# A change to a kernel

A Trainium2 kernel in Tile. Each change is traced through the code before it is run; then its result is given, and at the end why.

## The inputs

From the reference program:

~~~python
D_MODEL = 1024
BATCH = 1
SEQ = 1024
DEPTH = 1
GRID_W = 64
CTX_LEN = 256
N_MIXERS = 2
CONV_WIDTH = 3
GLA_HEADS = 4
GLA_DK_TOT = D_MODEL // 2
GLA_DV_TOT = D_MODEL
GLA_DK = GLA_DK_TOT // GLA_HEADS
GLA_DV = GLA_DV_TOT // GLA_HEADS
GLA_GATE_RANK = 16
GLA_TAU = 16.0
GLA_CHUNK = 64
D_FF = -(-8 * D_MODEL // (3 * 256)) * 256
N_ADA = 6
EPS = 1e-6
kernel_name = "hybrid_conv_gla_diffusion_trunk"
_drawn_inputs = setup_inputs
def setup_inputs(seed: int = 0) -> dict:
    key = jax.random.key(seed)
    ks = jax.random.split(key, 24)
    n_conv = (DEPTH + N_MIXERS - 1) // N_MIXERS
    n_gla = DEPTH // N_MIXERS
    nrm = lambda k, shape, s: jax.random.normal(k, shape, jnp.float32) * s
    d = D_MODEL
    return {
        "x": nrm(ks[0], (BATCH, SEQ, d), 1.0),
        "c": nrm(ks[1], (BATCH, d), 1.0),
        "ctx": nrm(ks[2], (BATCH, CTX_LEN, d), 1.0),
        "c_ctx": nrm(ks[3], (d,), 1.0),
        "ada_w": nrm(ks[4], (DEPTH, d, N_ADA * d), 0.5 * d ** -0.5),
        "ada_b": nrm(ks[5], (DEPTH, N_ADA * d), 0.01),
        "norm1_g": 1.0 + nrm(ks[6], (DEPTH, d), 0.02),
        "norm2_g": 1.0 + nrm(ks[7], (DEPTH, d), 0.02),
        "conv_w_in": nrm(ks[8], (n_conv, d, 3 * d), d ** -0.5),
        "conv_w": nrm(ks[9], (n_conv, CONV_WIDTH, d), CONV_WIDTH ** -0.5),
        "conv_w_out": nrm(ks[10], (n_conv, d, d), d ** -0.5),
        "gla_w_in": nrm(ks[11], (n_gla, d, 2 * GLA_DK_TOT + 2 * GLA_DV_TOT), d ** -0.5),
        "gla_b_r": nrm(ks[12], (n_gla, GLA_DV_TOT), 0.01),
        "gla_w_a1": nrm(ks[13], (n_gla, 2, d, GLA_GATE_RANK), d ** -0.5),
        "gla_w_a2": nrm(ks[14], (n_gla, 2, GLA_GATE_RANK, GLA_DK_TOT), GLA_GATE_RANK ** -0.5),
        "gla_b_a": nrm(ks[15], (n_gla, 2, GLA_DK_TOT), 0.01),
        "gla_norm_g": 1.0 + nrm(ks[16], (n_gla, GLA_DV), 0.02),
        "gla_w_out": nrm(ks[17], (n_gla, GLA_DV_TOT, d), GLA_DV_TOT ** -0.5),
        "ffn_w_in": nrm(ks[18], (DEPTH, d, 2 * D_FF), d ** -0.5),
        "ffn_w_out": nrm(ks[19], (DEPTH, D_FF, d), D_FF ** -0.5),
        "final_g": 1.0 + nrm(ks[20], (d,), 0.02),
    }
def setup_inputs(seed=0):
    import zlib
    import numpy as np
    out = dict(_drawn_inputs(seed))
    spreads = {}
    factors = {'ada_b': 3.418, 'norm1_g': 4.455, 'norm2_g': 34.029, 'final_g': 8.688}
    for name, (base, spread) in spreads.items():
        noise = np.random.default_rng([zlib.crc32(name.encode()), seed]).standard_normal(out[name].shape)
        drawn = base * np.exp(spread * noise) if base else spread * noise
        out[name] = __import__('jax').numpy.asarray(drawn.astype(out[name].dtype))
    for name, factor in factors.items():
        out[name] = (out[name] * factor).astype(out[name].dtype)
    return out
~~~

## The kernel

This version passes the check below. Parts that the changes do not touch are left out, as marked.

~~~python
import itertools
from contextlib import ExitStack, nullcontext
import concourse.bass as bass
import concourse.tile as tile
from concourse import mybir
from concourse.masks import make_identity
from concourse._compat import with_exitstack
F32 = mybir.dt.float32
F32R = mybir.dt.float32r
AF = mybir.ActivationFunctionType
ALU = mybir.AluOpType
ENG = mybir.EngineType
P = 128
H = 512
GRID_W = 64
EPS = 1e-6
TERMS = ((0, 0), (0, 1), (1, 0))
@with_exitstack
def trunk_kernel(ctx: ExitStack, tc: tile.TileContext, x, c, ada_w, ada_b, norm1_g, norm2_g,
# ... lines 20 to 22 left out
    T, D = x.shape
    KD = D // P
    KH = KD // 2
    NT = T // P
    TH = H // P
    FF = ffn_w_out.shape[1]
    NF = FF // P
    FH = NF // 2
# ... lines 31 to 34 left out
    sb = ctx.enter_context(tc.tile_pool(name="sb", bufs=1))
    dram = ctx.enter_context(tc.tile_pool(name="dram", bufs=1, space=bass.MemoryType.DRAM))
    psp = ctx.enter_context(tc.tile_pool(name="psp", bufs=8, space=bass.MemoryType.PSUM))
    def f(ap):
        return ap.bitcast(F32)
    def t_s(name, shape, dt=F32):
        return sb.tile(shape, dt, name=name, tag="s", bufs=32)
    def t_sr(name, shape):
        return t_s(name, shape, F32R)
    def t_wop(name, shape):
        return sb.tile(shape, F32R, name=name, tag="wop", bufs=8)
    def t_wraw(name, shape):
        return sb.tile(shape, F32, name=name, tag="wraw", bufs=5)
    def t4(name, shape=None):
        return sb.tile(shape or [P, D], F32, name=name, tag="t4", bufs=3)
    def t2(name, shape=None):
        return sb.tile(shape or [P, H], F32, name=name, tag="t2", bufs=6)
    def tiny(name):
        return sb.tile([P, 1], F32, name=name, tag="tiny", bufs=8)
    def bank(name):
        return psp.tile([P, H], F32, name=name, tag="ps")
    def sub(o, a, b):
        return nc.vector.tensor_tensor(o, a, b, op=ALU.subtract)
    def add(o, a, b):
        return nc.vector.tensor_tensor(o, a, b, op=ALU.add)
    def mul(o, a, b):
        return nc.vector.tensor_tensor(o, a, b, op=ALU.mult)
    def split(hi, lo, raw):
        nc.scalar.copy(hi, raw)
        sub(lo, raw, f(hi))
# ... lines 65 to 82 left out
        ps = bank(f"{name}_ps")
# ... lines 84 to 94 left out
        for _ in range(n):
# ... lines 96 to 112 left out
        ps = bank("cols_ps")
# ... lines 114 to 158 left out
    class AdaRow:
# ... lines 160 to 173 left out
        def sums(self, n):
# ... lines 175 to 177 left out
            elif n == 2:
                acc = self.acc = t2(f"{self.name}_acc", [P, self.nj, self.w]) if self.paired else r0
                add(acc, r0, r1)
                low, high = slice(0, P // 2), slice(P // 2, P)
# ... lines 182 to 245 left out
    QUARTER = {(0, 0): "11", (0, 1): "12", (1, 0): "21", (1, 1): "22"}
    A = {}
    def a_tiles(name, kp):
        A[name, kp] = [t_sr(f"A{name}{s}{kp}", [P, 2, H]) for s in "hl"]
        return A[name, kp]
    def operand(name, kp, raw):
        split(*a_tiles(name, kp), raw)
# ... lines 253 to 278 left out
    def h_of(k, h):
        hi, lo = A[QUARTER[h, k // KH], k % KH // 2]
        return hi[:, k % 2, :], lo[:, k % 2, :]
    def modulate1(k, h, vector=False):
        o, by, plus = xT[h][k // 2][:, k % 2, :], scale1[:, k:k + 1], shift1[:, k:k + 1]
# ... lines 284 to 289 left out
    def modulate1_both(k, raw=None):
        o, by, plus = xT[0][k // 2][:, k % 2, :], scale1[:, k:k + 1], shift1[:, k:k + 1]
        nc.scalar.activation(h_of(k, 0)[0], o, AF.Identity, scale=by, bias=plus)
        nc.vector.tensor_scalar(o if raw is None else raw, o, by, plus, op0=ALU.mult, op1=ALU.add)
    def low1(k, h):
        hi, lo = h_of(k, h)
# ... lines 296 to 300 left out
    for kp in range(2):
# ... lines 302 to 316 left out
    def term0(k, pair, terms=range(3)):
        if pair not in xbank:
            xbank[pair] = bank("x%d_%d" % pair)
        for i in terms:
            wi, hi = TERMS[i]
# ... lines 322 to 334 left out
        (i, j), ps = pair, xbank.pop(pair)
# ... lines 336 to 346 left out
    class First:
# ... lines 348 to 353 left out
        def weights(self, half):
            self.w = [t_wop("wf%s%d_%d_%d" % ((s, half) + self.pair), [P, KH, P]) for s in "hl"]
            split(*self.w, self.raw[:, half * KH:(half + 1) * KH, :])
        def products(self, half):
            if half == 0:
                xbank[self.pair] = bank("x%d_%d" % self.pair)
            for k in range(KH):
                for i, (wi, hi) in enumerate(TERMS):
                    nc.tensor.matmul(xbank[self.pair], lhsT=self.w[wi][:, k, :], rhs=h_of(half * KH + k, 0)[hi],
                                     start=(half == 0 and k == 0 and i == 0), stop=(half == 1 and k == KH - 1 and i == 2),
                                     skip_group_check=True)
            if half == 0:
                save_p1(self.pair, t2("p1_%d_%d" % self.pair))
            else:
                first_done(self.pair)
    vd = dram.tile([KD, P, T], F32, name="vd")
    class Mixes:
        PLAN = (("P5", "S1"), ("P6", "S2"), ("P7", "S3"), ("P4", "22"), ("P3", "S4"))
        SUMS = {"P5": ("11", "12", "11"), "P6": ("11", "22", "11"), "P7": ("12", "22", "12"), "P4": ("21", "21", "11")}
# ... lines 373 to 386 left out
        def sum(self, pname):
            b = self.raw
            if pname in self.SUMS:
                o, x, y = self.SUMS[pname]
                sub(b[o], b[x], b[y])
        def split(self, pname):
            w = self.w[pname] = [t_wop(f"B{pname}{s}_m{self.n}", [P, KH, 2 * P]) for s in "hl"]
            split(*w, self.raw[self.SUMS[pname][0] if pname in self.SUMS else "22"])
        def product(self, q, a):
# ... lines 396 to 398 left out
            for k in range(KH):
                for n, (wi, hi) in enumerate(TERMS):
                    nc.tensor.matmul(self.ps[a], lhsT=self.w[pname][wi][:, k, a * P:(a + 1) * P],
                                     rhs=A[aname, k // 2][hi][:, k % 2, :],
                                     start=(q == 0 and k == 0 and n == 0), stop=(k == KH - 1 and n == 2),
                                     skip_group_check=q > 0)
        def after(self, q, a):
            (i, j), ps = self.pairs[a], self.ps[a]
            if q == 0:
                if a == 0:
                    self.z5 = [None] * 2
                self.z5[a] = t2(f"z5_{self.n}_{a}")
                nc.scalar.copy(self.z5[a], ps)
                nc.scalar.copy(ps, self.p1[:, a])
                if j == 2:
                    for n in range(2):
                        mixed[i, n] = t_s(f"u{i}_{n}", [P, 2, H])
                    nc.sync.dma_start(mixed[i, 0][:, 0, :], aside[len(PAIRS) + i])
            elif q == 1:
                add(self.p1[:, a], ps, self.z5[a])
            elif q == 2:
# ... lines 420 to 422 left out
                else:
                    add(self.z5[a], ps, self.z5[a])
                    mul(to, to, self.z5[a])
            elif q == 3:
                self.put(mixed[i, 0][:, 1, :], ps, j)
                nc.scalar.copy(ps, self.p1[:, a])
# ... lines 429 to 433 left out
        def put(self, to, ps, j):
            if j == 2:
                nc.scalar.copy(to, ps)
            else:
                mul(to, ps, to)
    class Convolution:
        def __init__(self, i):
            self.i, self.cv = i, {}
        def load(self):
            self.gate = t2(f"gate11_{self.i}")
            nc.sync.dma_start(self.gate, aside[len(PAIRS) + KH + self.i])
        def step(self, n, k):
            i = self.i
            ct = i + n * KH
            cw = [cwc[:, t * KD + ct:t * KD + ct + 1] for t in range(3)]
            u = mixed[i, n].rearrange("p h (r w) -> p (h r) w", w=GRID_W)
            if k == 0:
                self.cv[n] = t_s(f"cv{i}_{n}", [P, 2, H])
                nc.scalar.mul(self.cv[n], mixed[i, n], cw[1])
                return
            cv = self.cv[n].rearrange("p h (r w) -> p (h r) w", w=GRID_W)
            o, src, by = (cv[:, :, 1:], u[:, :, :-1], cw[0]) if k == 1 else (cv[:, :, :-1], u[:, :, 1:], cw[2])
            nc.vector.scalar_tensor_tensor(o, src, by, o, op0=ALU.mult, op1=ALU.add)
            if k == 2:
                mixed[i, n] = self.cv[n]
                if n == 0:
                    mul(self.cv[0][:, 0, :], self.cv[0][:, 0, :], self.gate)
    class Pair:
        PLAN = {"P1": ("X", "11"), "P6": ("X", "S2"), "P7": ("X", "S3"), "P4": ("X", "22"), "P2": ("Y", "12"),
                "P5": ("Z", "S1"), "P3": ("Z", "S4")}
        def __init__(self, name, columns, where=t_wraw):
            self.name, self.w, self.banks, self.raw, self.done = name, {}, {}, [], []
            for j, src in enumerate(columns):
# ... lines 467 to 489 stand in the diff
                if first:
                    self.banks[into] = bank(f"{into}_{self.name}")
# ... lines 492 to 497 stand in the diff
                                                  stop=(kp == 1 and kk == 1 and i == 2),
                                                  skip_group_check=not first)
                self.last_mm = mm.ins
                self.done.append(name)
                self.after(name, ps)
        def after(self, name, ps):
            if name == "P1":
                self.e = t4(f"e_{self.name}")
                self.p1, self.u2 = self.e[:, :H], self.e[:, H:]
                nc.scalar.copy(self.p1, ps)
            elif name == "P6":
                nc.scalar.copy(self.u2, ps)
            elif name == "P7":
                self.u3 = t2(f"u3_{self.name}")
                nc.scalar.copy(self.u3, ps)
                if "Z" in self.banks:
                    self.c22(self.banks["Z"], self.u3)
            elif name == "P5" and "P7" in self.done:
                self.c22(ps, self.u3)
            elif name == "P2":
                self.c11(ps, self.p1)
            elif name == "P4":
                self.c21(ps)
            elif name == "P3":
# ... lines 522 to 525 left out
    def in_turn(pairs, count, between=None):
        prev, pairs = None, itertools.islice(pairs, count)
        for p in itertools.chain(pairs, [None]):
            started = p is not None and "X" in p.banks
            if p is not None:
                if started and "P6" not in p.w:
                    p.weights()
                p.products("P6" if started else "P1")
            if prev is not None:
                prev.products("P4", "P3")
                if between:
                    between(prev)
            if p is not None:
                count -= 1
                if "P6" not in p.w:
                    p.weights()
                for name in ("P2", "P6", "P5", "P7") if count else ("P6", "P2", "P7", "P5"):
                    if name not in p.done:
                        p.products(name)
            prev = p
    def operands(raw):
        s1 = [t_wraw(f"S1_{kp}", [P, 2, H]) for kp in range(2)]
        for kp in range(2):
            add(s1[kp], raw[1][kp], raw[1][kp + 2])
            operand("S1", kp, s1[kp])
        yield
        for kp in range(2):
            sub(s1[kp], s1[kp], raw[0][kp])
            operand("S2", kp, s1[kp])
        yield
        for kp in range(2):
            sub(raw[1][kp], raw[0][kp], raw[1][kp])
            operand("S3", kp, raw[1][kp])
        yield
        for kp in range(2):
            sub(raw[0][kp + 2], raw[0][kp + 2], s1[kp])
            operand("S4", kp, raw[0][kp + 2])
        yield
    g_rows = [dram.tile([1, 1, D], F32, name=f"g{n}_row") for n in (1, 2)]
    rows3 = dram.tile([1, 2, D], F32, name="rows3")
    pieces = [(2, 1, 0, H), (2, 1, H, H)] + [(3, 2, d0, 2 * P) for d0 in range(0, D, 2 * P)]
    pending = []
    def start_piece(p, tile):
        with tc.issue_after(p.last_load):
            a = AdaRow(*pieces.pop(0))
# ... lines 571 to 573 left out
        pending.append(a)
    x1d = dram.tile([T, D], F32, name="x1d")
    x1_ss = cst.tile([P, 2 * NT], F32, name="x1_ss")
    h2 = [[None] * KH, [None] * KH]
    xr = {}
    def h2_pair(t):
        h, ts = t // TH, slice((t % TH) * P, (t % TH + 2) * P)
        for g in range(KH):
            ps = bank(f"x1T{t}_{g}")
            for i in range(2):
                for n in range(2):
                    k = 2 * g + i
                    nc.tensor.transpose(ps[:, (2 * i + n) * P:(2 * i + n + 1) * P], xr[t + n][:, k * P:(k + 1) * P], ident)
            if t % TH == 0:
                h2[h][g] = t_s(f"h2_{g}_{h}", [P, 2, H])
            for i in range(2):
                k = 2 * g + i
                o, src = h2[h][g][:, i, ts], ps[:, 2 * i * P:2 * (i + 1) * P]
                if i:
                    nc.scalar.activation(o, src, AF.Identity, scale=scale2[:, k:k + 1], bias=shift2[:, k:k + 1])
                else:
                    nc.vector.tensor_scalar(o, src, scale2[:, k:k + 1], shift2[:, k:k + 1], op0=ALU.mult, op1=ALU.add)
    def columns2():
        rows = t2("rows3s")[:2 * KD, :P]
        nc.gpsimd.dma_start(rows, rows3.rearrange("o j (k p) -> (o j k) p", p=P))
        ps = bank("cols3")
        nc.tensor.transpose(ps[:, :2 * KD], rows, ident[:2 * KD, :2 * KD])
        add(shift2, ps[:, :KD], ab[:, 3 * KD:4 * KD])
        add(scale2, ps[:, KD:2 * KD], ab1[:, 4 * KD:5 * KD])
        mul(scale2, scale2, g2c)
    order = [ft for i in range(FH) for ft in (i, i + FH)]
    class Gate(Pair):
# ... lines 606 to 613 stand in the diff
            self.sa = t2(f"sa_{self.ft}")
            add(self.sa, ps, p1)
            nc.scalar.activation(self.sa, self.sa, AF.Silu)
        def c21(self, ps):
            self.sc = t2(f"sc_{self.ft}")
            nc.scalar.activation(self.sc, ps, AF.Silu)
        def c22(self, ps, u3):
            add(u3, ps, u3)
        def c12(self, ps, u2):
            add(u2, ps, u2)
        def finish(self):
# ... lines 625 to 630 stand in the diff
        ada[0].load()
        ada[0].load()
        load0(0)
        more = []
        def next_loads(k):
            if k < KD:
                ada.append(Ada(k, (5, 6, 7) if k == 1 else ()))
                ada[k].load()
                ada[k].load()
                load0(k)
            elif k == KD:
                xs.extend(Tokens(TH + i) for i in range(TH))
            elif k == KD + 1:
# ... lines 644 to 646 left out
            elif k == KD + 2:
# ... lines 648 to 658 left out
        for i in range(TH):
# ... lines 660 to 672 left out
            xs[i].copies(*(range(KH) if i < TH - 2 else range(2) if i < TH - 1 else (0,)))
# ... lines 674 to 676 left out
        ada[0].total("sum")
# ... lines 678 to 680 left out
        ada_ps.append(bank("ada_ps"))
# ... lines 682 to 782 left out
        def sum_of(name, kp):
            r11, r12, r21, r22 = xT[0][kp], xT[0][kp + 2], xT[1][kp], xT[1][kp + 2]
# ... lines 785 to 787 left out
            elif name == "S2":
                sub(s1[kp], s1[kp], r11)
            elif name == "S3":
                sub(r21, r11, r21)
            elif name == "S4":
                sub(r12, r12, s1[kp])
        def split_of(name, kp):
            operand(name, kp, {"S1": s1[kp], "S2": s1[kp], "S3": xT[1][kp], "S4": xT[0][kp + 2], "22": xT[1][kp + 2]}[name])
        ms = [Mixes(n) for n in range(6)]
        xs[TH + 2].scale()
        more[1].weights(0)
        copied(TH)
        more[0].products(0)
        more[2].weights(0)
# ... lines 802 to 804 left out
        more[1].products(0)
        xs[TH + 3].scale()
        more[3].weights(0)
# ... lines 808 to 810 left out
        more[2].products(0)
        more[4].weights(0)
# ... lines 813 to 816 left out
        more[3].products(0)
        more[0].weights(1)
        sum_of("S1", 0)
        more[4].products(0)
# ... lines 821 to 823 left out
        for n in range(2):
            for name in ("11", "12"):
                ms[n].load(name, t_s)
        more[1].weights(1)
        split_of("S1", 0)
        more[0].products(1)
        more[2].weights(1)
        sum_of("S1", 1)
        more[1].products(1)
        more[3].weights(1)
        split_of("S1", 1)
        ms[0].sum("P5")
        for n in range(2):
            for name in ("22", "21"):
                ms[n].load(name)
            ms[n].load("p1")
        more[4].weights(1)
        more[2].products(1)
        ms[0].split("P5")
        ms[1].sum("P5")
        more[3].products(1)
        ms[1].split("P5")
        sum_of("S2", 0)
        more[4].products(1)
        nc.scalar.copy(halves_r, halves)
        conv = [Convolution(i) for i in range(KH)]
        rows = [AdaRow(*p) for p in pieces]
# ... lines 851 to 857 stand in the diff
        for n in range(2, 6):
            for q, p in enumerate(("P5", "P6", "P7", "P4", "P3")):
                at[10 * n + 2 * q - 6] = (n, p)
        before = ("S2", 0)
        def sum_item(i):
            if i in at:
                (sum_of if isinstance(at[i][0], str) else lambda n, p: ms[n].sum(p))(*at[i])
        def split_item(i):
            item = at.get(i, ("S2", 0) if i < 0 else None)
            if item is None:
                return
            if item[0] == "22":
                split_of("22", 0)
                split_of("22", 1)
            elif isinstance(item[0], str):
                split_of(*item)
            else:
                ms[item[0]].split(item[1])
        def also(t, *units):
            ahead[t][1].extend(units)
        def loads(t, *units):
            ahead[t][0].extend(units)
# ... lines 880 to 885 left out
        for i, at6 in enumerate((((17, 17, 22), (19, 19, 21)), ((30, 30, 32), (28, 28, 31)),
                                 ((37, 41, 42), (44, 46, 49)), ((50, 51, 52), (53, 54, 55)))):
            loads(at6[0][0] - 2, conv[i].load)
            for n in range(2):
                for k, t in enumerate(at6[n]):
                    also(t, lambda i=i, n=n, k=k: conv[i].step(n, k))
# ... lines 892 to 897 left out
        for r, (at_load, at_scale, at_sum) in enumerate(ROWS):
            for k in range(4):
                loads(at_load[k], lambda r=r, k=k: rows[r].load(t_s if k or r in (0, 3) else t4))
                also(at_scale[k], lambda r=r, k=k: rows[r].scale(k))
                also(at_sum[k], lambda r=r, k=k: rows[r].sums(k))
            if r == 1:
                loads(at_sum[3] - 3, rows[r].load_bias)
                also(at_sum[3] + 2, lambda r=r: rows[r].row(g_rows[0], True))
            elif r in (3, 4):
                also(at_sum[3] + 2, lambda r=r: rows[r].row(rows3))
        wr, wop, vop = {}, {}, {}
        quarter = conv_w_out.rearrange("(n i p) d -> i p n d", n=2, p=P)
        def w_load(name, where):
            dh, kh = int(name[0]) - 1, int(name[1]) - 1
            for kp in range(2):
                wr[name, kp] = where[kp](f"wo{name}_{kp}", [P, 2, H])
                nc.sync.dma_start(wr[name, kp], quarter[2 * kh + kp][:, :, dh * H:(dh + 1) * H])
        def w_scale(name, kp):
            d0 = (int(name[0]) - 1) * H
            mul(wr[name, kp], wr[name, kp], g1[:, None, d0:d0 + H].broadcast_to([P, 2, H]))
        def w_high(pname, name, kp):
            wop[pname, kp] = [t_sr(f"wo{s}_{pname}_{kp}", [P, 2, H]) for s in "hl"]
            nc.scalar.copy(wop[pname, kp][0], wr[name, kp])
        def w_low(pname, name, kp):
            hi, lo = wop[pname, kp]
            sub(lo, wr[name, kp], f(hi))
        def w_sum(o, x, y, kp, op=sub):
            op(wr[o, kp], wr[x, kp], wr[y, kp])
        vr = {}
        def v_load(h):
            for kp in range(2):
                o = t_s(f"v1{h}_{kp}", [P, 2, H])
# ... lines 930 to 935 left out
        def v_high(pname, name, kp):
            vop[pname, kp] = [t_wop(f"v{s}_{pname}_{kp}", [P, 2, H]) for s in "hl"]
            for n, raw in v_parts(name, kp):
                nc.scalar.copy(vop[pname, kp][0][:, n, :], raw)
        def v_low(pname, name, kp):
            hi, lo = vop[pname, kp]
            for n, raw in v_parts(name, kp):
                sub(lo[:, n, :], raw, f(hi)[:, n, :])
        def v_sum(o, x, y, kp):
            ps = [v_parts(name, kp) for name in (o, x, y)]
            for n in range(2) if any(len(p) > 1 for p in ps) else (slice(0, 2),):
                sub(*[p[0][1][:, n, :] if len(p) == 1 else p[n][1] for p in ps])
        YPLAN = {"P1": "X", "P2": "Y", "P5": "Z", "P6": "X", "P7": "X", "P4": "X", "P3": "Z"}
        ybank, x1a, x1b, ss, rstd = {}, {}, {}, {}, {}
        L, R = slice(0, H), slice(H, D)
        def y_product(pname, j, between=None):
            into = YPLAN[pname]
            first = pname in ("P1", "P2", "P5", "P3")
# ... lines 954 to 962 stand in the diff
                                         start=first and kp == 0 and n == 0 and i == 0, stop=kp == 1 and n == 1 and i == 2,
                                         skip_group_check=not first)
        def square(t, x1, cols):
            junk = t2(f"sq{t}")
            i = 2 * t + (cols is R)
            ss[t, cols.start] = x1_ss[:, i:i + 1]
            nc.scalar.activation(junk, x1[:, cols], AF.Square, accum_out=ss[t, cols.start])
        def mean_half(t, cols):
            s = ss[t, cols.start]
            nc.scalar.activation(s, s, AF.Identity, scale=1.0 / D, bias=eps)
        def normed(t, x1, last, first):
# ... lines 974 to 982 stand in the diff
            if pname == "P1":
                x1a[j], x1b[j] = [t_s(f"x1_{t}", [P, D]) for t in (a, b)]
                nc.scalar.copy(x1a[j][:, L], ps)
                nc.gpsimd.dma_start(x1a[j][:, L], x[a * P:(a + 1) * P, L], accum_op=ALU.add)
                nc.sync.dma_start(x1a[j][:, R], x[a * P:(a + 1) * P, R])
            elif pname == "P2":
                add(x1a[j][:, L], ps, x1a[j][:, L])
                square(a, x1a[j], L)
                mean_half(a, L)
            elif pname == "P5":
                nc.scalar.copy(x1b[j][:, R], ps)
            elif pname == "P6":
                add(x1b[j][:, L], ps, x1b[j][:, R])
                nc.gpsimd.dma_start(x1b[j], x[b * P:(b + 1) * P, :], accum_op=ALU.add)
            elif pname == "P7":
                add(x1b[j][:, R], ps, x1b[j][:, R])
                square(b, x1b[j], R)
                mean_half(b, R)
            elif pname == "P4":
                add(x1a[j][:, R], ps, x1a[j][:, R])
                square(a, x1a[j], R)
                normed(a, x1a[j], R, L)
            else:
                add(x1b[j][:, L], ps, x1b[j][:, L])
                square(b, x1b[j], L)
                normed(b, x1b[j], L, R)
        g1 = t_wraw("g1", [P, D])
        s_of = [None] * 2
        def w_new(kp):
            wr["S", kp] = t_s(f"wS_{kp}", [P, 2, H])
            w_sum("S", "21", "22", kp, add)
        UNITS = {"c": w_scale, "wh": w_high, "wl": w_low, "vh": v_high, "vl": v_low, "ws": w_sum, "vs": v_sum,
                 "n": w_new, "w": w_load, "v": v_load}
        def at_step(t, *units):
            for u in units:
                (loads if u[0] in ("w", "v") else also)(t, lambda u=u: UNITS[u[0]](*u[1:]))
        Y0 = 60
        loads(50, lambda: nc.gpsimd.dma_start(g1, g_rows[0][0].broadcast_to([P, D])))
        at_step(51, ("w", "11", (t_wraw, t_wraw)))
        at_step(52, ("v", 0))
        at_step(54, ("w", "21", (t_wraw, t_wraw)))
        at_step(54, ("v", 1))
        at_step(56, ("w", "12", (t_s, t_s)))
        at_step(58, ("w", "22", (t4, t4)))
        at_step(54, ("c", "11", 0), ("wh", "P1", "11", 0))
        at_step(55, ("c", "11", 1), ("wh", "P1", "11", 1))
        at_step(56, ("wl", "P1", "11", 0), ("vh", "P1", "11", 0))
        at_step(57, ("wl", "P1", "11", 1), ("vh", "P1", "11", 1))
        at_step(58, ("vl", "P1", "11", 0), ("c", "12", 0), ("wh", "P2", "12", 0))
        at_step(59, ("vl", "P1", "11", 1), ("c", "12", 1), ("wh", "P2", "12", 1))
        also(Y0, lambda: rows[5].row(rows3))
        at_step(Y0, ("wl", "P2", "12", 0), ("vh", "P2", "21", 0), ("wl", "P2", "12", 1), ("vh", "P2", "21", 1))
        at_step(Y0 + 1, ("c", "21", 0), ("vl", "P2", "21", 0), ("c", "22", 0))
        at_step(Y0 + 2, ("vl", "P2", "21", 1), ("c", "21", 1), ("c", "22", 1))
        at_step(Y0 + 3, ("n", 0), ("wh", "P5", "S", 0), ("vs", "11", "12", "11", 0))
        at_step(Y0 + 4, ("vh", "P5", "11", 0), ("n", 1), ("wh", "P5", "S", 1), ("wl", "P5", "S", 0))
        at_step(Y0 + 5, ("vs", "11", "12", "11", 1), ("vh", "P5", "11", 1), ("vl", "P5", "11", 0))
        at_step(Y0 + 6, ("wl", "P5", "S", 1), ("vl", "P5", "11", 1))
        at_step(Y0 + 7, ("ws", "S", "S", "11", 0), ("wh", "P6", "S", 0), ("vs", "11", "22", "11", 0))
        at_step(Y0 + 8, ("vh", "P6", "11", 0), ("wl", "P6", "S", 0), ("vs", "11", "22", "11", 1))
        at_step(Y0 + 9, ("vh", "P6", "11", 1), ("ws", "S", "S", "11", 1), ("wh", "P6", "S", 1), ("vl", "P6", "11", 0))
        at_step(Y0 + 10, ("vl", "P6", "11", 1), ("wl", "P6", "S", 1))
        at_step(Y0 + 11, ("vs", "12", "22", "12", 0), ("ws", "11", "11", "21", 0), ("wh", "P7", "11", 0))
        at_step(Y0 + 12, ("vh", "P7", "12", 0), ("vs", "12", "22", "12", 1), ("wl", "P7", "11", 0))
        at_step(Y0 + 13, ("vh", "P7", "12", 1), ("vl", "P7", "12", 0), ("ws", "11", "11", "21", 1), ("wh", "P7", "11", 1))
        at_step(Y0 + 14, ("vl", "P7", "12", 1), ("wl", "P7", "11", 1))
        at_step(Y0 + 15, ("vs", "21", "21", "11", 0), ("vs", "21", "21", "11", 1), ("wh", "P4", "22", 0))
        at_step(Y0 + 16, ("vh", "P4", "21", 0), ("wh", "P4", "22", 1), ("wl", "P4", "22", 0))
        at_step(Y0 + 17, ("vh", "P4", "21", 1), ("vl", "P4", "21", 0), ("wl", "P4", "22", 1))
        at_step(Y0 + 18, ("vl", "P4", "21", 1), ("ws", "12", "12", "S", 0), ("wh", "P3", "12", 0))
        at_step(Y0 + 19, ("ws", "12", "12", "S", 1), ("wh", "P3", "12", 1), ("wl", "P3", "12", 0))
        at_step(Y0 + 20, ("vh", "P3", "22", 0), ("wl", "P3", "12", 1))
        at_step(Y0 + 21, ("vh", "P3", "22", 1), ("vl", "P3", "22", 0))
        at_step(Y0 + 22, ("vl", "P3", "22", 1))
        also(Y0 + 10, columns2)
# ... lines 1058 to 1152 stand in the diff
        if pending:
            with tc.issue_after(p.last_mm):
                if any(pending[0].fold(g_rows[1]) for _ in range(2)):
                    pending.pop()
        elif pieces:
            start_piece(p, t_wraw)
    queued = []
    def load(o, src):
        with tc.issue_after(queued[-1]) if queued else nullcontext():
            queued.append(nc.sync.dma_start(o, src).ins)
    ksteps = [(k, min(2, FH - k)) for k in range(0, FH, 2)]
    wq = {"11": (0, 0), "12": (0, 1), "21": (1, 0), "22": (1, 1)}
    tchain, raw11 = {}, {}
    def wsource(pname, k, n):
        def part(name, where=t_wraw):
            o = where(f"w3_{pname}_{name}_{k}", [P, 2, H])
            kh, nh = wq[name]
            r0 = (kh * FH + k) * P
            load(o[:, :n], ffn_w_out[r0:r0 + n * P, nh * H:(nh + 1) * H].rearrange("(k p) n -> p k n", p=P))
            return o[:, :n]
        if pname == "P1":
            raw11[k] = part("11")
            return raw11[k]
        if pname == "P2":
            o = part("21")
            sub(tchain[k], o, tchain[k])
            return o
        if pname == "P3":
            return part("22")
        if pname == "P7":
            o = part("22")
            sub(o, o, part("12"))
            return o
        if pname == "T1":
            tchain[k] = part("12", t_s)
            sub(tchain[k], tchain[k], raw11.pop(k))
        elif pname == "P6":
            sub(tchain[k], part("22"), tchain[k])
        return tchain[k]
    PRODUCTS = {"P1": "11", "P5": "S1", "P6": "S2", "P2": "12", "P7": "S3", "P3": "S4", "P4": "22"}
    def weights3(pname, k, n):
        wr = wsource(pname, k, n)
        wt = t_sr if pname == "P4" and k >= 8 else t_wop
        hi, lo = [wt(f"w3{s}_{pname}_{k}", [P, 2, H])[:, :n] for s in "hl"]
        nc.scalar.copy(hi, wr)
        return hi, lo, wr
    def tokens3(pname, k, n):
        hi, lo = [t_sr(f"a3{s}_{pname}_{k}", [P, 2, H])[:, :n] for s in "hl"]
        load(f(lo), ad[PRODUCTS[pname]][k:k + n].rearrange("k p t -> p k t"))
        nc.scalar.copy(hi, f(lo))
        return hi, lo, f(lo)
    def low3(hi, lo, raw):
        return sub(lo, raw, f(hi))
# ... lines 1206 to 1212 stand in the diff
        for k, n in ksteps[:2]:
            early[k] = tokens3("P1", k, n), weights3("P1", k, n)
            for operand3 in early[k]:
                low3(*operand3)
    in_turn(itertools.chain(three[2:], map(later_gate, order[3:])), NF - 2, between_gates)
    top, bot = [None] * TH, [None] * TH
    L, R = slice(0, H), slice(H, D)
    def x1_part(t, name, cols, tile):
        x1 = tile(f"{name}{t}", [P, cols.stop - cols.start])
        load(x1, x1d[t * P:(t + 1) * P, cols])
        return x1
    def residual_part(t, z, to, x1, cols):
        mul(to, z, g2[:, cols])
        add(to, to, x1)
        i = 2 * t + (cols is R)
        nc.scalar.activation(x1, to, AF.Square, accum_out=parts[:, i:i + 1])
    parts = cst.tile([P, 2 * NT], F32, name="parts")
    x1b = [None] * TH
    def top_left(t):
        zl = top[t][:, L]
        residual_part(t, zl, zl, x1_part(t, "x1l", L, t2), L)
        mul(zl, zl, fg[:, L])
# ... lines 1235 to 1243 left out
    def rsqrt(s, name, q):
        r = tiny(f"{name}_r")
        nc.vector.reciprocal(r, q)
        nc.vector.scalar_tensor_tensor(q, r, s, q, op0=ALU.mult, op1=ALU.add)
        nc.vector.reciprocal(r, q)
        return r
    def epilogue(pname, t, z):
        if pname == "P1":
            top[t] = t_s(f"top{t}", [P, D])
            nc.scalar.copy(top[t][:, L], z)
        elif pname == "P5":
            bot[t] = t_s(f"bot{t}", [P, D])
            nc.scalar.copy(bot[t][:, R], z)
        elif pname == "P6":
            nc.scalar.copy(top[t][:, R], z)
        elif pname == "P2":
# ... lines 1260 to 1263 left out
        elif pname == "P7":
            nc.scalar.copy(bot[t][:, L], z)
            x1 = x1b[t] = x1_part(t + TH, "x1", slice(0, D), t_s)
            zr = bot[t][:, R]
            add(zr, bot[t][:, L], zr)
            residual_part(t + TH, zr, zr, x1[:, R], R)
            mul(zr, zr, fg[:, R])
            if t >= 2:
                top_left(t)
        elif pname == "P3":
# ... lines 1274 to 1290 left out
    class LastTile:
        CUT, SCALED = H // 2, H + H // 4
# ... lines 1293 to 1300 left out
        def split_x1(self):
            c = self.columns(1)
            x1 = sb.tile([P, 2, H - self.CUT], F32R, name="zl_x1", tag="wraw", bufs=5)
# ... lines 1304 to 1307 left out
        def weights(self, hi, lo, scaled):
            c = self.columns(1)
            split(hi[:, :, c], lo[:, :, c], scaled)
# ... lines 1311 to 1314 left out
        def half(self, i):
            c = self.columns(i)
            t, z, x1, zf = self.t, self.zs[i][:, c], x1b[self.t][:, c], bot[self.t][:, c]
# ... lines 1318 to 1351 left out
    for pname in PRODUCTS:
# ... lines 1353 to 1357 left out
        ops, prepared = [], set(early)
        final = pname == "P4"
        def low(k):
            for operand3 in ops[k // 2]:
                ins = low3(*operand3)
            if final:
                scaled_weights(k, ops[k // 2][1][2])
            return ins
# ... lines 1366 to 1424 left out
def kernel(**inputs):
# ... lines 1426 to 1432 left out
    for name in _INS:
        a = _np.ascontiguousarray(inputs[name])
        arrays[f"in_{name}_dram"] = a
        args.append(nc.dram_tensor(f"in_{name}_dram", a.shape, _mybir.dt.from_np(a.dtype), kind="ExternalInput").ap())
    for i, (shape, dtype) in enumerate(_OUTS):
        dt = _mybir.dt.from_np(_np.dtype(dtype))
        args.append(nc.dram_tensor(f"out_{i}_dram", shape, dt, kind="ExternalOutput").ap())
# ... lines 1440 to 1444 left out
~~~

## The check

Each version is built for the chip and then run in the instruction-level simulator with its race detector on. The run must end, and the outputs must be finite and agree with the reference within bounds. A version can fail by a data race, a semaphore race, a deadlock, NaN or inf, wrong values, a read of memory that it has not written, or a refusal by the build. The simulator fills memory that was never written with NaN and refuses most reads of bytes that still belong to an earlier tile. Tile gives a tile its slot at its first write; tiles of one tag take their slots in the order in which the code first writes them, while other ready work may be reordered; a deadlock over slots is found when the kernel is built. The race detector takes semaphore waits and drains, with what follows from them, as order. Queue order serves between TensorE's matmuls and transposes, except in the row-tile case below; on another engine it does not order a compute instruction's write after an earlier compute instruction's read, whatever the distance. It also counts as data races, when nothing orders them, two engines on one PSUM bank and 32-partition quadrant, reads included; two matmuls from different row tiles of one tiling mode into one bank and quadrant; and two Pool instructions in which different Q7 cores both read or both write the same 16 partitions, the cores being counted from each operand's start partition. A wait on an engine's compute instruction covers its earlier compute instructions. Most reads of SBUF or PSUM bytes last written under another tensor's name are refused, padding included.

## Change 1, to the kernel above

~~~diff
--- before.py
+++ after.py
@@ -467,23 +467,34 @@
                 raw = where(f"wr_{name}_{j}", [P, KD, P])
                 self.last_load = nc.sync.dma_start(raw, src.rearrange("(k p) n -> p k n", p=P)).ins
                 self.raw.append(raw)
-        def first(self, pname):
-            self.weight(pname, self.raw[0][:, KH:, :] if pname == "P2" else self.raw[0][:, :KH, :])
-        def weight(self, pname, raw, tile=t_wop):
+            self.quarters = {f"{k + 1}{n + 1}": raw[:, k * KH:(k + 1) * KH, :] for n, raw in enumerate(self.raw)
+                             for k in range(2)}
+        RAW = {"P1": "11", "P2": "21", "P5": "11", "P3": "22", "P6": "22", "P7": "12", "P4": "21"}
+        SUMS = {"P5": ("12", "11"), "P7": ("22", "12"), "P6": ("22", "11"), "P4": ("21", "22")}
+        def sum(self, pname):
+            b = self.quarters
+            sub(b[self.RAW[pname]], *[b[q] for q in self.SUMS[pname]])
+        def high(self, pname, tile=t_wop):
             w = self.w[pname] = tile(f"B{pname}_{self.name}", [P, 2, KH, P])
-            split(w[:, 0], w[:, 1], raw)
-        def weights(self, tile=t_wop):
-            (b11, b21), (b12, b22) = [(raw[:, :KH, :], raw[:, KH:, :]) for raw in self.raw]
-            sub(b11, b12, b11)
-            self.weight("P5", b11, tile)
-            self.weight("P3", b22)
-            sub(b12, b22, b12)
-            sub(b22, b22, b11)
-            self.weight("P6", b22, tile)
-            self.weight("P7", b12, tile)
-            sub(b21, b21, b22)
-            self.weight("P4", b21, tile)
-        def products(self, *names):
+            nc.scalar.copy(w[:, 0], self.quarters[self.RAW[pname]])
+        def low(self, pname):
+            w = self.w[pname]
+            sub(w[:, 1], self.quarters[self.RAW[pname]], f(w[:, 0]))
+        def weight(self, pname):
+            self.high(pname)
+            self.low(pname)
+        def weights(self):
+            if "P5" not in self.w:
+                self.sum("P5")
+                self.weight("P5")
+            self.weight("P3")
+            self.sum("P7")
+            self.sum("P6")
+            self.weight("P6")
+            self.weight("P7")
+            self.sum("P4")
+            self.weight("P4")
+        def products(self, *names, between=None):
             for name in names:
                 into, aname = self.PLAN[name]
                 first = into not in self.banks
@@ -492,6 +503,8 @@
                 ps, w = self.banks[into], self.w[name]
                 for kp in range(2):
                     for kk in range(2):
+                        if kp and kk and between:
+                            between()
                         for i, (wi, hi) in enumerate(TERMS):
                             mm = nc.tensor.matmul(ps, lhsT=w[:, wi, 2 * kp + kk, :], rhs=A[aname, kp][hi][:, kk, :],
                                                   start=(first and kp == 0 and kk == 0 and i == 0),
@@ -606,8 +619,8 @@
         def __init__(self, ft, where=t_wraw):
             self.ft = ft
             super().__init__(f"f{ft}", [ffn_w_in[:, j * FF + ft * P:j * FF + (ft + 1) * P] for j in range(2)], where)
-        def weights(self, tile=t_wop):
-            super().weights(tile)
+        def weights(self):
+            super().weights()
             if self.ft == order[-1]:
                 start_output()
         def c11(self, ps, p1):
@@ -625,6 +638,32 @@
             at = self.at = t_s(f"a_{self.ft}", [P, 2, H])
             mul(at[:, 1, :], self.u3, self.sc)
             mul(at[:, 0, :], self.u2, self.sa)
+    ad = {n: dram.tile([FH, P, H], F32, name=f"ad_{n}") for n in ("11", "12", "22", "S1", "S2", "S3", "S4")}
+    acts = {}
+    sums_left = []
+    def spill(p):
+        i = p.ft % FH
+        acts[p.ft] = p.at
+        if p.ft < FH:
+            nc.gpsimd.dma_start(ad["11"][i], p.at[:, 0, :])
+            return
+        nc.gpsimd.dma_start(ad["12"][i], p.at[:, 0, :])
+        nc.gpsimd.dma_start(ad["22"][i], p.at[:, 1, :])
+        if i == FH - 1:
+            sums_left.append(i)
+        else:
+            spill_sums(i)
+    def spill_sums(i):
+        a, at = acts.pop(i), acts.pop(i + FH)
+        sx, sy = t_s(f"asx_{i}", [P, 2, H]), t_s(f"asy_{i}", [P, 2, H])
+        add(sx[:, 0, :], a[:, 1, :], at[:, 1, :])
+        sub(sx[:, 1, :], sx[:, 0, :], a[:, 0, :])
+        sub(sy[:, 0, :], a[:, 0, :], a[:, 1, :])
+        sub(sy[:, 1, :], at[:, 0, :], sx[:, 1, :])
+        nc.gpsimd.dma_start(ad["S1"][i], sx[:, 0, :])
+        nc.gpsimd.dma_start(ad["S2"][i], sx[:, 1, :])
+        nc.gpsimd.dma_start(ad["S3"][i], sy[:, 0, :])
+        nc.gpsimd.dma_start(ad["S4"][i], sy[:, 1, :])
     with in_order(ENG.SP, ENG.DVE, ENG.Activation, ENG.PE):
         xs = [Tokens(t) for t in range(TH)]
         ada = [Ada(0, (0, 1, 6, 7))]
@@ -851,7 +890,7 @@
         for r in (1, 3):
             rows[r].first, rows[r].paired, rows[r - 1].paired = rows[r - 1], True, True
         del pieces[:]
-        ahead = [([], []) for _ in range(90)]
+        ahead = [([], []) for _ in range(120)]
         items = [("S2", 1), (0, "P6"), (1, "P6"), ("S3", 0), ("S3", 1), (0, "P7"), (1, "P7"), ("22", 0), (0, "P4"),
                  ("S4", 0), ("S4", 1), (1, "P4"), (0, "P3"), (1, "P3")]
         at = dict(zip(range(len(items)), items))
@@ -954,9 +993,9 @@
             if first:
                 ybank[into, j] = bank(f"y{into}_{j}")
             for kp in range(2):
-                if kp and between:
-                    between()
                 for n in range(2):
+                    if kp and n and between:
+                        between()
                     for i, (vi, wi) in enumerate(TERMS):
                         nc.tensor.matmul(ybank[into, j], lhsT=vop[pname, kp][vi][:, n, j * P:(j + 1) * P],
                                          rhs=wop[pname, kp][wi][:, n, :],
@@ -974,9 +1013,12 @@
             r = rstd_of(ss[t, last.start], f"x1_{t}", ss[t, first.start])
             nc.gpsimd.dma_start(x1d[t * P:(t + 1) * P, :], x1)
             rstd[t] = r
-        def scaled_x1(t, x1):
+        def scaled_x1(t, x1, vector):
             xr[t] = (t4 if t < TH else t_s)(f"xr{t}", [P, D])
-            nc.scalar.mul(xr[t], x1, rstd[t])
+            if vector:
+                nc.vector.tensor_scalar(xr[t], x1, rstd[t], None, op0=ALU.mult)
+            else:
+                nc.scalar.mul(xr[t], x1, rstd[t])
         def y_after(pname, j):
             ps = ybank[YPLAN[pname], j]
             a, b = j, j + TH
@@ -1058,95 +1100,78 @@
         gates = []
         for n, t in ((0, 13), (1, 14), (2, 20)):
             loads(Y0 + t, lambda n=n: gates.append(Gate(order[n], t_s if n == 2 else t_wraw)))
-        for n, t in ((0, 23), (1, 24)):
-            also(Y0 + t, lambda n=n: gates[n].first("P1"))
-        for n, t in ((0, 25), (1, 26)):
-            also(Y0 + t, lambda n=n: gates[n].first("P2"))
+        s2 = [None] * 2
+        def h_sum(name, kp):
+            r11, r12, r21, r22 = h2[0][kp], h2[0][kp + 2], h2[1][kp], h2[1][kp + 2]
+            if name == "S1":
+                s2[kp] = t_s(f"S1_{kp}f", [P, 2, H])
+                add(s2[kp], r21, r22)
+            elif name == "S2":
+                sub(s2[kp], s2[kp], r11)
+            elif name == "S3":
+                sub(r21, r11, r21)
+            else:
+                sub(r12, r12, s2[kp])
+        def h_raw(name, kp):
+            return {"11": h2[0][kp], "12": h2[0][kp + 2], "22": h2[1][kp + 2], "S1": s2[kp], "S2": s2[kp],
+                    "S3": h2[1][kp], "S4": h2[0][kp + 2]}[name]
+        def h_high(name, kp):
+            nc.scalar.copy(a_tiles(name, kp)[0], h_raw(name, kp))
+        def h_low(name, kp):
+            hi, lo = A[name, kp]
+            sub(lo, h_raw(name, kp), f(hi))
+        UNITS.update({"gs": lambda n, p: gates[n].sum(p), "gh": lambda n, p, *tile: gates[n].high(p, *tile),
+                      "gl": lambda n, p: gates[n].low(p), "hs": h_sum, "hh": h_high, "hl": h_low,
+                      "x": lambda t, vector=False: scaled_x1(t, (x1b if t >= TH else x1a)[t % TH], vector), "m": h2_pair})
+        F0 = Y0 + 28
         for j in range(TH):
-            also(Y0 + 22 + j, lambda j=j: scaled_x1(j, x1a[j]))
-            if j < 2:
-                also(Y0 + 26 + j, lambda j=j: scaled_x1(j + TH, x1b[j]))
-        mid = {24: lambda: h2_pair(0), 26: lambda: h2_pair(2)}
-        also(Y0 + 27, lambda: operand("11", 0, h2[0][0]), lambda: operand("11", 1, h2[0][1]))
+            at_step(Y0 + 22 + j, ("x", j, True))
+        at_step(Y0 + 23, ("gh", 0, "P1"), ("gh", 1, "P1"), ("gl", 0, "P1"))
+        at_step(Y0 + 24, ("gl", 1, "P1"))
+        mid = {Y0 + 23: ("m", 0), Y0 + 25: ("m", 2), F0: ("m", 4), F0 + 1: ("m", 6)}
+        at_step(Y0 + 26, ("gh", 0, "P2"), ("hh", "11", 0), ("hh", "11", 1), ("gl", 0, "P2"), ("hl", "11", 0))
+        at_step(Y0 + 27, ("x", 4), ("hl", "11", 1), ("hh", "12", 0), ("x", 5), ("hl", "12", 0))
+        at_step(F0, ("hh", "12", 1), ("gh", 2, "P1"), ("gh", 1, "P2"), ("hl", "12", 1), ("gl", 2, "P1"), ("x", 6), ("gl", 1, "P2"))
+        at_step(F0 + 1, ("x", 7), ("gh", 2, "P2"), ("gl", 2, "P2"))
+        at_step(F0 + 2, ("gs", 0, "P5"), ("gh", 0, "P5", t_sr), ("gs", 1, "P5"), ("gl", 0, "P5"))
+        at_step(F0 + 3, ("hs", "S1", 0), ("hh", "S1", 0), ("hs", "S1", 1), ("hh", "S1", 1))
+        at_step(F0 + 4, ("gh", 1, "P5", t_sr), ("hl", "S1", 0), ("hl", "S1", 1))
+        at_step(F0 + 5, ("gl", 1, "P5"), ("gh", 0, "P3"), ("gs", 2, "P5"), ("gh", 2, "P5", t_sr), ("gl", 0, "P3"))
+        at_step(F0 + 6, ("gl", 2, "P5"), ("hs", "S2", 0), ("hh", "S2", 0), ("gs", 0, "P7"), ("gs", 0, "P6"), ("gh", 0, "P6"))
+        at_step(F0 + 7, ("hs", "S2", 1), ("hh", "S2", 1), ("hl", "S2", 0), ("gh", 1, "P3"), ("gl", 0, "P6"))
+        at_step(F0 + 8, ("gl", 1, "P3"), ("hl", "S2", 1), ("gs", 1, "P7"), ("gs", 1, "P6"), ("gh", 1, "P6"))
+        at_step(F0 + 9, ("gl", 1, "P6"), ("hs", "S3", 0), ("hh", "S3", 0), ("gh", 0, "P7"))
+        at_step(F0 + 10, ("hs", "S3", 1), ("hh", "S3", 1), ("gl", 0, "P7"), ("hl", "S3", 0), ("gh", 1, "P7"))
+        at_step(F0 + 11, ("hl", "S3", 1), ("hh", "22", 0), ("gl", 1, "P7"), ("gs", 0, "P4"), ("gh", 0, "P4"))
+        at_step(F0 + 12, ("hh", "22", 1), ("hl", "22", 0), ("gl", 0, "P4"), ("gs", 1, "P4"), ("gh", 1, "P4"))
+        at_step(F0 + 13, ("hl", "22", 1), ("hs", "S4", 0), ("hh", "S4", 0), ("gl", 1, "P4"))
+        at_step(F0 + 14, ("hs", "S4", 1), ("hh", "S4", 1), ("hl", "S4", 0))
+        at_step(F0 + 15, ("hl", "S4", 1))
+        FSTEPS = [(n, p) for p in ("P1", "P2", "P5") for n in range(3)] + [(n, p) for p in ("P6", "P7", "P4", "P3") for n in range(2)]
         YORDER = ("P1", "P2", "P5", "P6", "P7", "P4", "P3")
         order5 = [(n, q) for q in range(5) for n in range(2)] + [(n, q) for n in range(2, 6) for q in range(5)]
-        for t in range(Y0 + 28):
+        for t in range(F0 + len(FSTEPS)):
             for unit in ahead[t][0]:
                 unit()
             sum_item(t)
             split_item(t - 1)
             for unit in ahead[t][1]:
                 unit()
+            between = (lambda t=t: UNITS[mid[t][0]](*mid[t][1:])) if t in mid else None
             if t < Y0:
                 n, q = order5[t // 2]
                 ms[n].product(q, t % 2)
                 ms[n].after(q, t % 2)
+            elif t < F0:
+                pname, j = YORDER[(t - Y0) // TH], (t - Y0) % TH
+                y_product(pname, j, between)
+                y_after(pname, j)
             else:
-                pname, j = YORDER[(t - Y0) // TH], (t - Y0) % TH
-                y_product(pname, j, mid.get(t - Y0))
-                y_after(pname, j)
-    for j in range(2, TH):
-        scaled_x1(j + TH, x1b[j])
-    ad = {n: dram.tile([FH, P, H], F32, name=f"ad_{n}") for n in ("11", "12", "22", "S1", "S2", "S3", "S4")}
-    acts = {}
-    sums_left = []
-    def spill(p):
-        i = p.ft % FH
-        acts[p.ft] = p.at
-        if p.ft < FH:
-            nc.gpsimd.dma_start(ad["11"][i], p.at[:, 0, :])
-            return
-        nc.gpsimd.dma_start(ad["12"][i], p.at[:, 0, :])
-        nc.gpsimd.dma_start(ad["22"][i], p.at[:, 1, :])
-        if i == FH - 1:
-            sums_left.append(i)
-        else:
-            spill_sums(i)
-    def spill_sums(i):
-        a, at = acts.pop(i), acts.pop(i + FH)
-        sx, sy = t_s(f"asx_{i}", [P, 2, H]), t_s(f"asy_{i}", [P, 2, H])
-        add(sx[:, 0, :], a[:, 1, :], at[:, 1, :])
-        sub(sx[:, 1, :], sx[:, 0, :], a[:, 0, :])
-        sub(sy[:, 0, :], a[:, 0, :], a[:, 1, :])
-        sub(sy[:, 1, :], at[:, 0, :], sx[:, 1, :])
-        nc.gpsimd.dma_start(ad["S1"][i], sx[:, 0, :])
-        nc.gpsimd.dma_start(ad["S2"][i], sx[:, 1, :])
-        nc.gpsimd.dma_start(ad["S3"][i], sy[:, 0, :])
-        nc.gpsimd.dma_start(ad["S4"][i], sy[:, 1, :])
+                n, pname = FSTEPS[t - F0]
+                gates[n].products(pname, between=between)
+                if pname == "P3":
+                    spill(gates[n])
     two, three = gates[:2], gates
-    for pname in ("P1", "P2"):
-        three[2].first(pname)
-    for p in two:
-        p.products("P1")
-    for kp in range(2):
-        operand("12", kp, h2[0][kp + 2])
-    three[2].products("P1")
-    h2_pair(TH)
-    two[0].products("P2")
-    h2_pair(TH + 2)
-    for p in three[1:]:
-        p.products("P2")
-    for p in two:
-        p.weights(t_sr)
-    three[2].weights()
-    ops = operands(h2)
-    next(ops)
-    for p in three:
-        p.products("P5")
-    next(ops)
-    for p in two:
-        p.products("P6")
-    next(ops)
-    for p in two:
-        p.products("P7")
-    for kp in range(2):
-        operand("22", kp, h2[1][kp + 2])
-    for p in two:
-        p.products("P4")
-    next(ops)
-    for p in two:
-        p.products("P3")
-        spill(p)
     pieces += [(5, 1, 0, H), (5, 1, H, H)]
     def between_gates(p):
         spill(p)
@@ -1206,7 +1231,7 @@
     def later_gate(ft):
         p = Gate(ft)
         for pname in ("P1", "P2"):
-            p.first(pname)
+            p.weight(pname)
         return p
     early = {}
     def start_output():
~~~

### Trace

1. The hunks in order.
 - `Pair`: `first/weight/weights` become `quarters`, `RAW`, `SUMS`, `sum/high/low/weight/weights`. Tags are wop (8 slots of 4096 B) and s (32 slots of 4096 B).
 - `products` gains `between`, called once, at kp=1, kk=1.
 - `Gate.weights` loses its argument.
 - `ad`, `acts`, `spill`, `spill_sums` move above the `in_order` block.
 - `ahead` grows from 90 to 120 entries.
 - `y_product` calls `between` at kp=1, n=1.
 - `scaled_x1` can use VectorE.
 - The schedule of the first three gates moves inside the `in_order` block as 17 steps from F0 = 88. The straight-line code after the block goes.
 - `later_gate` calls `weight`.

2. Quarters. `f"{k + 1}{n + 1}"` makes "21" the lower K half of raw[0], as the removed `(b11, b21)` did. In-place sums: P5 is b11=b12-b11, P7 is b12=b22-b12, P6 is b22=b22-b11, P4 is b21=b21-b22. All four match the removed subtractions. Does the unit order keep the sources intact? Gate 0: gl P1 at 83, gs P5 at 90; gl P3 at 93, then gs P7 and gs P6 at 94 in that order; gs P4 at 99, after gl P2 at 86. Gate 1: gl P3 opens step 96, then gs P7, gs P6. Gate 2: gl P1 at 88, gs P5 at 93. `weights()` afterwards skips P5 because it is in `self.w`. The values hold.

3. Activation sums. S1=r21+r22 at 91, after `("m", 6)` at 89 fills h2[1]. S2 at 94 and 95 follows hl S1 at 92. S3=r11-r21 at 97/98 and S4=r12-s2 at 101/102 come after hl 12 and hl S2. Same formulas as `operands`. The products: P1 at 88..90 needs A11 (86/87); P2 at 91..93 needs A12 (87/88); P5 at 94..96 needs S1 (92); P6 at 97/98 needs S2 lows (95, 96); P7 at 99/100 needs S3 lows (98, 99); P4 at 101/102 needs 22 (100, 101); P3 at 103/104 needs S4 (102, 103). Each operand is made before its reader. FSTEPS has 9+8=17 items, the last t is 104, below 120.

4. Transposes. xr0..xr3 at 82..85 need rstd from y_after P4 at 80..83: each is one step or more earlier. `mid` 83 reads xr0, xr1; 85 reads xr2, xr3. xr3 needs a fourth t4 slot of 3; xr0's is free after step 83. xr4, xr5 at 87 need P3 j=0,1 (84, 85); xr6 at 88 needs j=2 (86); xr7 at 89 needs j=3 (87). `mid` 88 and 89 read them afterwards. The three `e_` tiles at 88..90 take t4 after xr1..xr3 are done at 85. VectorE `tensor_scalar` with a [P,1] fp32 scalar from SBUF is legal.

5. wop at step 83. P4 and P3 operands hold all 8 slots, yet gh 0 P1 and gh 1 P1 want two before `y_product("P4", 3)` in the text. Can PE be waiting for them? The kp=0 matmuls of that product need only older work and release the hi and lo tiles of kp=0, exactly two. The h2_pair that needs ScalarE comes after them, at kp=1, n=1. ScalarE then resumes. At 86 g0P2 takes a kp=1 slot. From 88 on the count stays at 6 or less.

6. PSUM, 8 banks. At 83 only X banks live, since P5's Z banks were drained. In the gate phase there are three X, at most three Z and passing Y banks; at 88/89 there are one or two X banks beside the rotating transpose banks. h2_pair within an open group writes other banks, so no `start` clears that group's bits.

7. t2, 6 slots. sa0, sa1, sa2, u3_0, u3_1, sc_0 fill it; sc_1 at step 102 is a seventh. Now the engines are held in order, so is this a cycle? sc_1 is a ScalarE write. The S4 highs stand before it on ScalarE. Step 103 needs hl S4 1 (VectorE) and PE; gate 0's `finish` is two VectorE `mul`s, which release sa0, u3_0 and sc_0. Lines 522 to 525, the P3 branch, are left out, but printed `c12` is a VectorE add. ScalarE resumes; no cycle in the printed lines.

8. Tag s, 32 slots. Later gates read A for all seven names, so the A tiles stay: 28 in the end. At the end of step 93: h2 8, A 12, s2 2, gate 2 raw 2, P5 weights 3 = 27. At 95: A S2 brings it to 29 at most. At 97: 28 at entry, then S3's sum releases r11. From 99 to 103 new A tiles alternate with released h2 and s2 tiles, with a peak of 31. Earlier, at 89: h2 8, A 8, xr 4, raw 2, x1b at most 4 = 26. All fit.

9. After hl S4 1: A 28 + gate 2 raw 2 = 30. at_0 makes 31, at_1 makes 32. `spill_sums(0)` then wants asx and asy: 34. In the removed code `three[2].weights()` ran before, so raw was already free and 28+4=32 fitted. Is this a deadlock? at_0 and at_1 are released only after asx and asy are written, so the slots must come from gate 2's raw. Their last readers are in gate 2's `weights()`, called first by `in_turn`, after the `in_order` block. Those instructions write wop tiles or the raw in place, none of tag s. At that point g0P3 and g1P3 are finished, so four wop tiles (P3, P6, P7, P4) have slots. They read nothing from asx. Slot order binds only tiles of one tag, and other ready work may go first. The asx add is on the last VectorE stretch of the block; `in_turn` lies outside, so the printed structure puts no order between them. The raws are released and asx, asy get them. The definition of `in_order` is left out; if its chain reached past the block, this would close a cycle.

10. Correction check on step 9: are other s tiles needed before the raws go? Gate 2's P6 product uses existing A and banks; gate 3's raw is wraw, 5 slots, with gates 0 and 1's four released by their P4 lows at 100 and 101. Nothing else stands in front.

11. Spill. order[0]=0 and order[1]=11=FH, so g0 stores ad11[0] and g1 pops acts 0 and 11. The lists are defined before use. DRAM tiles are tracked by Tile, GpSimd DMAs included. UNITS names resolve at call time, and `between` binds t.

12. Weighing. Values, operands, banks and wop close by printed lines. The riskiest new access is the first write of asx_0 with 32 s slots occupied. It is relieved by gate 2's `self.weight("P4")` and the lows before it, which need no s slot and lie outside the `in_order` block. The rest of the risk is a build-time deadlock there. The forecast is a pass.

Verdict before the run: it passes the check (chance of passing: 66 in 100).

### Result

The version passed the check.

## Why change 1 passed

A near version deadlocked:

~~~text
DeadlockException: Deadlock detected!
Tile A22l1_3479 (needed by I-3501, InstTensorTensor from kernel.py::57) is waiting for a slot of tag 's' of pool 'sb' (bufs=32); all of that tag's slots are held by A11h0_3097, A11h1_3100, A11l0_3098, A11l1_3101, A12h0_3129, A12h1_3156, A12l0_3130, A12l1_3157, A22h0_3456, A22h1_3478, A22l0_3457, AS1h0_3285, AS1h1_3290, AS1l0_3286, AS1l1_3291, AS2h0_3354, AS2h1_3375, AS2l0_3355, AS2l1_3376, AS3h0_3416, AS3h1_3435, AS3l0_3417, AS3l1_3436, BP3_f0_3330, BP3_f11_3379, BP4_f0_3461, BP4_f11_3484, S1_0f_3283, S1_1f_3288, h2_2_0_2998, h2_3_0_3006, h2_3_1_3207.
[cut]
~~~

From that version to this one:

~~~diff
--- before.py
+++ after.py
@@ -1137,12 +1137,12 @@
         at_step(F0 + 3, ("hs", "S1", 0), ("hh", "S1", 0), ("hs", "S1", 1), ("hh", "S1", 1))
         at_step(F0 + 4, ("gh", 1, "P5", t_sr), ("hl", "S1", 0), ("hl", "S1", 1))
-        at_step(F0 + 5, ("gl", 1, "P5"), ("gh", 0, "P3", t_sr), ("gs", 2, "P5"), ("gh", 2, "P5", t_sr), ("gl", 0, "P3"))
-        at_step(F0 + 6, ("gl", 2, "P5"), ("hs", "S2", 0), ("hh", "S2", 0), ("gs", 0, "P7"), ("gs", 0, "P6"), ("gh", 0, "P6", t_sr))
-        at_step(F0 + 7, ("hs", "S2", 1), ("hh", "S2", 1), ("hl", "S2", 0), ("gh", 1, "P3", t_sr), ("gl", 0, "P6"))
-        at_step(F0 + 8, ("gl", 1, "P3"), ("hl", "S2", 1), ("gs", 1, "P7"), ("gs", 1, "P6"), ("gh", 1, "P6", t_sr))
-        at_step(F0 + 9, ("gl", 1, "P6"), ("hs", "S3", 0), ("hh", "S3", 0), ("gh", 0, "P7", t_sr))
-        at_step(F0 + 10, ("hs", "S3", 1), ("hh", "S3", 1), ("gl", 0, "P7"), ("hl", "S3", 0), ("gh", 1, "P7", t_sr))
-        at_step(F0 + 11, ("hl", "S3", 1), ("hh", "22", 0), ("gl", 1, "P7"), ("gs", 0, "P4"), ("gh", 0, "P4", t_sr))
-        at_step(F0 + 12, ("hh", "22", 1), ("hl", "22", 0), ("gl", 0, "P4"), ("gs", 1, "P4"), ("gh", 1, "P4", t_sr))
+        at_step(F0 + 5, ("gl", 1, "P5"), ("gh", 0, "P3"), ("gs", 2, "P5"), ("gh", 2, "P5", t_sr), ("gl", 0, "P3"))
+        at_step(F0 + 6, ("gl", 2, "P5"), ("hs", "S2", 0), ("hh", "S2", 0), ("gs", 0, "P7"), ("gs", 0, "P6"), ("gh", 0, "P6"))
+        at_step(F0 + 7, ("hs", "S2", 1), ("hh", "S2", 1), ("hl", "S2", 0), ("gh", 1, "P3"), ("gl", 0, "P6"))
+        at_step(F0 + 8, ("gl", 1, "P3"), ("hl", "S2", 1), ("gs", 1, "P7"), ("gs", 1, "P6"), ("gh", 1, "P6"))
+        at_step(F0 + 9, ("gl", 1, "P6"), ("hs", "S3", 0), ("hh", "S3", 0), ("gh", 0, "P7"))
+        at_step(F0 + 10, ("hs", "S3", 1), ("hh", "S3", 1), ("gl", 0, "P7"), ("hl", "S3", 0), ("gh", 1, "P7"))
+        at_step(F0 + 11, ("hl", "S3", 1), ("hh", "22", 0), ("gl", 1, "P7"), ("gs", 0, "P4"), ("gh", 0, "P4"))
+        at_step(F0 + 12, ("hh", "22", 1), ("hl", "22", 0), ("gl", 0, "P4"), ("gs", 1, "P4"), ("gh", 1, "P4"))
         at_step(F0 + 13, ("hl", "22", 1), ("hs", "S4", 0), ("hh", "S4", 0), ("gl", 1, "P4"))
         at_step(F0 + 14, ("hs", "S4", 1), ("hh", "S4", 1), ("hl", "S4", 0))
~~~

The tight resource is tag `s`, with 32 slots. The near version built the P3, P6, P7 and P4 weights of gates 0 and 1 with `t_sr`.

Its message lists 32 holders: 23 A tiles, `BP3_f0`, `BP3_f11`, `BP4_f0`, `BP4_f11`, two S1 sums and three h2 tiles. `A22l1` was refused a slot. The P4 weights wait for products that read A22, and the P3 weights wait for products that read S4. The S4 sums, which would free the S1 sums, stand behind `("hl", "22", 1)`: the first in the same `at_step` line, the second in the next. Nothing could be released.

This version writes `("gh", 0, "P3")` and the like, so `def high(self, pname, tile=t_wop)` puts them in `wop`. Without those four, the same list is 28. Gate 2's two raws, if still live, make 30, and `A22l1` makes 31. `wop` holds at most five of these gate weights, of 8 slots.

The raws `wr_...` of gate 2 are absent from the holders. Likely its `weights()`, which lies outside the `in_order` block, had already run ahead. That same freedom would let `spill_sums` find slots later.

The deciding rule, that a tile takes its slot at its first write and waits when all of its tag's slots are held, comes from the section on the check and the message.

On a chip. No chip run of this version is shown, and a pass in the simulator leaves that open.

The trace in hindsight. Steps 8 and 9 decided it. The step 8 count holds on recounting: 27 at the end of step 93, 29 at 95, and a peak of 31 at 100 to 103. With `at_0` and `at_1` the total is 32, as step 9 says, and `spill_sums` needs gate 2's raws to have been released. The pass settles that doubt, and the sc_1 and wop doubts of steps 7 and 5. The near message agrees with step 9, since no raw is among the holders. Step 9 rested on the unprinted definition of `in_order`, and step 7 partly on the unprinted P3 branch. The trace did not single out the choice of `wop` over `s` for the late weights, though its counts include it.

To carry over. When weights of several gates are prepared ahead inside an ordered block, count each tag's live tiles at every step, and check that each waiting write's release does not stand behind it on the same engine; the choice of tag for the long-lived weights can decide it.
